# A change to a kernel

A Trainium2 kernel in Tile. Each change is traced through the code before it is run; then its result is given, and at the end why.

## The inputs

From the reference program:

~~~python
D_MODEL = 1024
BATCH = 1
SEQ = 2048
DEPTH = 1
CHUNK = 64
N_LEFT_CHUNKS = 8
HEAD_DIM = 64
D_ATT = 3 * D_MODEL // 8
D_RET = 3 * D_MODEL // 8
D_CONV = D_MODEL - D_ATT - D_RET
D_MIX = D_ATT + D_CONV + D_RET
H_ATT = D_ATT // HEAD_DIM
H_RET = D_RET // HEAD_DIM
CONV_K = 31
REL_CLIP = 128
D_FF = 4 * D_MODEL
D_PLE = 256
ROPE_THETA = 10000.0
EPS = 1e-6
SPLIT_SIZES = [D_ATT, D_ATT, D_ATT, 2 * D_CONV, D_RET, D_RET, D_RET, D_RET]
D_IN = sum(SPLIT_SIZES)
kernel_name = "hymba_style_chunk_causal_hybrid_trunk"
_first_inputs = setup_inputs
_narrow_inputs = setup_inputs
~~~

The reference program's inputs, by name, type and shape:

~~~text
x: float32 [1, 2048, 1024]
p: float32 [1, 1, 2048, 256]
norm_mix_g: float32 [1, 1024]
w_in: float32 [1, 1024, 3200]
qn_g: float32 [1, 64]
kn_g: float32 [1, 64]
rel_bias: float32 [1, 6, 257]
conv_w: float32 [1, 31, 256]
conv_b: float32 [1, 256]
conv_ln_g: float32 [1, 256]
conv_ln_b: float32 [1, 256]
conv_pw_w: float32 [1, 256, 256]
conv_pw_b: float32 [1, 256]
ret_gn_g: float32 [1, 384]
w_o: float32 [1, 1024, 1024]
norm_ffn_g: float32 [1, 1024]
w1: float32 [1, 1024, 4096]
w2: float32 [1, 4096, 1024]
norm_ple_g: float32 [1, 1024]
w_pg: float32 [1, 1024, 1024]
w_ple: float32 [1, 256, 1024]
~~~

## The kernel

This version passes the check below. Parts that the changes do not touch are left out, as marked.

~~~python
import math
from contextlib import ExitStack
import numpy as np
import concourse.bass as bass
import concourse.tile as tile
from concourse import mybir
from concourse.masks import make_identity
from concourse._compat import with_exitstack
F32 = mybir.dt.float32
F32R = mybir.dt.float32r
AF = mybir.ActivationFunctionType
ALU = mybir.AluOpType
AX = mybir.AxisListType
P = 128
D = 1024
S = 2048
T = 512
NB = S // T
NT = T // P
KT = D // P
HD = 64
NH = 6
NPAIR = NH // 2
NTAP = 31
DC = 256
DFF = 4096
EPS = 1e-6
UNIT = 1024
HALF = 512
AHEAD = 1500
LATE = -2000
AT, RT = (2, 4, 6), (3, 5, 7)
@with_exitstack
def trunk(ctx, tc, a, out):
    nc = tc.nc
    V, A, G = nc.vector, nc.scalar, nc.gpsimd
    clk, posn = [0.0], [0.0]
    class PE:
        @staticmethod
        def matmul(o, x, y, start, stop):
            n = y.shape[-1]
            clk[0] += max(n, 256) / 2400.0 if y.dtype == F32R else max(4 * n, 512) / 2400.0
            tc.keep_in_program_order(nc.tensor.matmul(o, x, y, start=start, stop=stop))
        @staticmethod
        def transpose(o, x, i):
            clk[0] += 256 / 2400.0
            tc.keep_in_program_order(nc.tensor.transpose(o, x, i))
    cpool = ctx.enter_context(tc.tile_pool(name="const", bufs=1))
    sp = ctx.enter_context(tc.tile_pool(name="sp", bufs=1))
    ps = ctx.enter_context(tc.tile_pool(name="ps", bufs=1, space=bass.MemoryType.PSUM))
    def ctile(name, shape, src=None, dt=F32):
        t = cpool.tile(shape, dt, tag=name, name=name)
        if src is not None:
            nc.sync.dma_start(t, src)
        return t
    def stile(tag, bufs, shape, name=None, dt=F32):
        return sp.tile(list(shape), dt, tag=tag, name=name or tag, bufs=bufs)
    def rawt(name):
        return stile("raw", 2, [P, UNIT], name)
    def whalf(name):
        return stile("w", 9, [P, 2, HALF], name, F32R)
    def big(name, slot):
        return stile(f"big{slot}", 1, [P, 8, T], name, F32R)
    def anat(name):
        return stile("anat", 4, [P, 512], name)
    def rnat(name):
        return stile("rnat", 4, [P, 512], name)
    def etmp(name):
        return stile("et", 4, [P, 256], name)
    def tmp(name, n):
        return stile("t", 4, [P, n], name)
    def kv(name, shape=(P, 512), dt=F32):
        return stile("kv", 17, shape, name, dt)
    def cv(name, dt=F32, n=T):
        return stile("cv", 5, [P, n], name, dt)
    def accb():
        return ps.tile([P, 512], F32, tag="acc", name="acc", bufs=2)
    def sb2(name):
        return ps.tile([P, 1024], F32, tag="s", name=name, bufs=2)
    def rbank(name):
        return ps.tile([P, 512], F32, tag="r", name=name, bufs=1)
    def pob(name):
        return ps.tile([P, NT, P], F32, tag="po", name=name, bufs=1)
    def f(t):
        return t.bitcast(F32)
    cnt = [0]
    def wunit(src, n=HALF):
        r = []
        with tc.high_priority(offset=AHEAD):
            raw = rawt("raw")
            nc.sync.dma_start(raw[:, : 2 * n], src)
            for c in range(2):
                w = whalf("w")
                x = raw[:, c * n : c * n + n]
                A.activation(w[:, 0, :n], x, AF.Copy)
                cnt[0] += 1
                eng = G if cnt[0] % 2 else V
                eng.tensor_tensor(w[:, 1, :n], x, f(w[:, 0, :n]), ALU.subtract)
                r.append(w)
        return r
    def wnat(srcs, n=HALF):
        ws = [w for s in srcs for w in wunit(s, n)]
        return lambda k: (ws[k][:, 0, :n], ws[k][:, 1, :n])
    def wstat(src):
        ws = wunit(src)
        return lambda k: tuple(ws[k // 4][:, i, (k % 4) * P : (k % 4) * P + P] for i in range(2))
    def mm3(o, x, y, start, stop):
        PE.matmul(o, x[0], y[0], start=start, stop=False)
        PE.matmul(o, x[0], y[1], start=False, stop=False)
        PE.matmul(o, x[1], y[0], start=False, stop=stop)
    def cost(n):
        return 3 * n / 2400.0
    def mm3s(o, x, y, start, stop):
        c = cost(o.shape[-1]) / 3
        PE.matmul(o, x[0], y[0], start=start, stop=False)
        yield c
        PE.matmul(o, x[0], y[1], start=False, stop=False)
        yield c
        PE.matmul(o, x[1], y[0], start=False, stop=stop)
    def gemm(items, nk, lag, lhs, rhs, n, evac):
        items = list(items)
        banks = {}
        for step in range((len(items) - 1) * lag + nk):
            for i, it in enumerate(items):
                k = step - i * lag
                if 0 <= k < nk:
                    if k == 0:
                        banks[i] = accb()
                    yield from mm3s(banks[i][:, :n], lhs(it, k), rhs(it, k), k == 0, k == nk - 1)
                    if k == nk - 1:
                        evac(it, banks.pop(i))
                    yield cost(n) / 3
    def tok(xh, xl, k0=0):
        return lambda t, k: (xh[:, k0 + k, t * P : t * P + P], xl[:, k0 + k, t * P : t * P + P])
    def stationary(w, nk, hi, lo, o):
        for k in range(nk):
            mm3(o, w(k), (hi(k), lo(k)), k == 0, k == nk - 1)
    def rstd(o, var, n):
        G.tensor_tensor(o, var, nhalf[:, :n], ALU.pow)
    def split_tr(b, hi, lo, scale):
        A.activation(hi, b, AF.Copy, scale=scale)
        V.scalar_tensor_tensor(lo, b, scale, f(hi), ALU.mult, ALU.subtract)
    def stat_steps(w, nk, hi, lo, o, n):
        for k in range(nk):
            yield from mm3s(o, w(k), (hi(k), lo(k)), k == 0, k == nk - 1)
            yield cost(n) / 3
    def sumsq(halves, junk, ss, t):
        for j in range(2):
            A.activation(junk[j], halves[j], AF.Square, scale=1.0 / 32.0, accum_out=ss[:, 2 * t + j : 2 * t + j + 1])
    def meansq(ss, c=0, n=NT):
        v = ss[:, : 2 * NT].rearrange("p (t j) -> p t j", j=2)[:, c : c + n]
        o = ss[:, 2 * NT + c : 2 * NT + c + n]
        V.scalar_tensor_tensor(o, v[:, :, 1], EPS, v[:, :, 0], ALU.add, ALU.add)
        return o
    def norm_tr(h, gidx, c, j, hi, lo):
        b = sb2("ntr")
        x = slice(c * 256, c * 256 + 256)
        for k in range(4):
            for i in range(2):
                PE.transpose(b[:, k * 256 + i * P : k * 256 + i * P + P], h[2 * c + i][j][:, k * P : k * P + P], ident)
        for k in range(4):
            g = ng[:, gidx, 4 * j + k : 4 * j + k + 1]
            split_tr(b[:, k * 256 : k * 256 + 256], hi[:, 4 * j + k, x], lo[:, 4 * j + k, x], g)
    def hstats(h, ss, t):
        junk = [tmp("junk", 512) for _ in range(2)]
        A.activation(junk[0], h[t][0], AF.Square, scale=1.0 / 32.0, accum_out=ss[:, 2 * t : 2 * t + 1])
        V.tensor_tensor_reduce(junk[1], h[t][1], h[t][1], 1.0 / D, 0.0, ALU.mult, ALU.add, ss[:, 2 * t + 1 : 2 * t + 2])
    cur = {}
    W = dict(qk=0.5, qs=1.5, st=2.6, ss=0.3, ts=1.3, vo=1.2, oo=1.2, r1=1.6, r2=1.2, r3=1.0, r4=3.0, c1=3.0, c2=1.0, c3=0.6)
    NFH = 3
    def xnorm(blk):
        xh, xl = big("xh", 0), big("xl", 1)
        cur["x"] = xh, xl
        tk = slice(blk * T, blk * T + T)
        ss = stile("xss", 1, [P, 40])
        def stats(t):
            x = [(anat if blk else rnat)("xs") for _ in range(2)]
            with tc.high_priority(offset=AHEAD):
                for j in range(2):
                    nc.sync.dma_start(x[j], a["x"][blk * T + t * P : blk * T + t * P + P, j * 512 : j * 512 + 512])
            sumsq(x, x, ss, t)
        for k in range(KT):
            raw = anat("xraw")
            with tc.high_priority(offset=AHEAD):
                nc.sync.dma_start(raw, a["xT"][k][:, tk])
            split_tr(raw, xh[:, k], xl[:, k], ng[:, 0, k : k + 1])
            yield
        for t in range(NT):
            stats(t)
            yield
        r = ss[:, 12:16]
        rstd(r, meansq(ss), NT)
        rk = ss[:, 16:40].rearrange("p (t n) -> p t n", n=NH)
        V.tensor_tensor(rk, kdec.unsqueeze(1).to_broadcast([P, NT, NH]),
                        r.unsqueeze(2).to_broadcast([P, NT, NH]), ALU.mult)
        cur["r"], cur["rk"] = r, rk
        yield
    def rbcast():
        b = rbank("rb")
        for t in range(NT):
            PE.transpose(b[:, t * P : t * P + P], cur["r"][:, t : t + 1].to_broadcast([P, P]), ident)
        R = cv("R")
        A.activation(R, b[:, :T], AF.Copy)
        return R
    def conv_proj(blk):
        xh, xl = cur["x"]
        hi, lo = (lambda k: xh[:, k]), (lambda k: xl[:, k])
        gls = []
        def sigmoid(b):
            sig = tmp("sig", T)
            V.tensor_tensor(sig, b, cur["R"], ALU.mult)
            A.activation(sig, sig, AF.Sigmoid)
            G.tensor_tensor(sig, sig, cur["R"], ALU.mult)
            return sig
        def glu(c, b, sig):
            gl = cv("gl", n=T + NTAP - 1)
            V.tensor_copy(gl[:, : NTAP - 1], hist[:, c])
            V.tensor_tensor(gl[:, NTAP - 1 :], b, sig, ALU.mult)
            V.tensor_copy(hist[:, c], gl[:, T:])
            gls.append(gl)
        if blk == 0:
            ss = [sb2("cvp") for _ in range(2)]
            bs = [s[:, i * 512 : i * 512 + 512] for s in ss for i in range(2)]
            for i in range(4):
                if i == 3:
                    cur["R"] = rbcast()
                yield from stat_steps(cur["w"][i], KT, hi, lo, bs[i], T)
            for c in range(2):
                glu(c, bs[2 * c + 1], sigmoid(bs[2 * c]))
        else:
            for c in range(2):
                if c == 0:
                    cur["R"] = rbcast()
                b = accb()
                yield from stat_steps(wstat(a["wc"][2 * c]), KT, hi, lo, b, T)
                sig = sigmoid(b)
                b = accb()
                yield from stat_steps(wstat(a["wc"][2 * c + 1]), KT, hi, lo, b, T)
                glu(c, b, sig)
        ys = []
        with tc.high_priority(offset=LATE):
            for c in range(2):
                gl = gls[c]
                y = cv("y")
                V.tensor_scalar(y, gl[:, :T], cw[:, c, 0:1], cvec[:, 0, c : c + 1], ALU.mult, ALU.add)
                for j in range(1, NTAP):
                    V.scalar_tensor_tensor(y, gl[:, j : j + T], cw[:, c, j : j + 1], y, ALU.mult, ALU.add)
                ys.append(y)
        cur["ys"] = ys
    def load_pw():
        cur["pw"] = pww = ctile("pww", [P, 2, 2 * DC], dt=F32R)
        raw = tmp("pwraw", 512)
        nc.sync.dma_start(raw, a["pw"])
        A.activation(pww[:, 0], raw, AF.Copy)
        V.tensor_tensor(pww[:, 1], raw, f(pww[:, 0]), ALU.subtract)
        yield
    def conv_mix():
        ys, pww = cur["ys"], cur["pw"]
        mh, ml = mix()
# ... lines 260 to 301 left out
    def att_proj(p):
        xh, xl = cur["x"]
        r = cur["r"]
        nats = [None] * NT
        v = kv("v", (P, NT, P))
        cur["an", p], cur["v", p] = nats, v
        def evac(t, b):
            n = anat("an")
            raw, sq = etmp("qk"), etmp("sq")
            rt = r[:, t : t + 1]
            A.activation(raw, b[:, :256], AF.Copy, scale=rt)
            A.activation(v[:, t], b[:, 256:384], AF.Copy, scale=rt)
            A.activation(sq, raw, AF.Square)
            ss = stile("ass", 4, [P, 12])
            V.tensor_reduce(ss[:, 0:4], sq.rearrange("p (g d) -> p g d", d=HD), AX.X, ALU.add)
            V.tensor_scalar(ss[:, 4:8], ss[:, 0:4], 1.0 / HD, EPS, ALU.mult, ALU.add)
            rstd(ss[:, 8:12], ss[:, 4:8], 4)
            G.tensor_tensor(n.rearrange("p (g r d) -> p g r d", r=2, d=HD),
                            raw.rearrange("p (g d) -> p g d", d=HD).unsqueeze(2).to_broadcast([P, 4, 2, HD]),
                            ss[:, 8:12].unsqueeze(2).unsqueeze(3).to_broadcast([P, 4, 2, HD]), ALU.mult)
            nats[t] = n
        rhs = wnat(a["wa"][p], 384)
        yield from gemm(range(NT), KT, 4, tok(xh, xl), lambda t, k: rhs(k), 384, evac)
    def mix():
        if "m" not in cur:
            cur["m"] = big("mh", 2), big("ml", 3)
        return cur["m"]
    def att_mix(p):
        nats, v = cur["an", p], cur["v", p]
# ... lines 331 to 356 left out
        def scores(t, h):
# ... lines 358 to 374 left out
            return s, pt, c0 // P, n // P
        def trans(t, h, s, pt, g0, nch):
            n = nch * P
            for c in range(nch):
                PE.transpose(s[:, c * P : c * P + P], pt[:, c * P : c * P + P], ident)
            pT = tmp("pT", 640)
            if h == 0:
                A.activation(pT[:, :n], s[:, :n], AF.Copy)
            else:
                V.tensor_copy(pT[:, :n], s[:, :n])
            return pT
        def values(t, h, pT, g0, nch):
            hr = slice(h * HD, h * HD + HD)
            for c in range(nch):
                g = g0 + c
                vv = vprev[:, g] if g < 4 else v[:, g - 4]
                PE.matmul(po[:, t, hr], pT[:, c * P : c * P + P], vv[:, hr], start=(c == 0), stop=(c == nch - 1))
                yield 0
        th = [(t, h) for t in range(NT) for h in range(2)]
        sc, rdy, pv = {}, {}, None
        for i in range(2):
            sc[i] = scores(*th[i])
            rdy[i] = clk[0] + W["st"]
            yield W["ss"]
        for i in range(8):
            yield rdy[i] - clk[0]
# ... lines 401 to 414 left out
        mh, ml = mix()
# ... lines 416 to 426 left out
    def ret_proj(blk, p):
        xh, xl = cur["x"]
# ... lines 429 to 434 left out
        nats = [None] * NT
        cur["rn", p] = nats
        def evac(t, b):
            n = rnat("rn")
            raw, rb = etmp("rqk"), etmp("rb")
            rt = r[:, t : t + 1]
            A.activation(raw, b[:, :256], AF.Copy, scale=rt)
            for h in range(2):
                x = slice(256 + h * HD, 256 + h * HD + HD)
                A.activation(n[:, x], b[:, x], AF.Copy, scale=rk[:, t, 2 * p + h : 2 * p + h + 1])
            A.activation(n[:, 384:], b[:, 384:], AF.Copy, scale=rt)
            bc = lambda x, m: x.unsqueeze(1).to_broadcast([P, m, 32])
            r4 = raw.rearrange("p (g s d) -> p g s d", s=2, d=32)
            b4 = rb.rearrange("p (g s d) -> p g s d", s=2, d=32)
            V.tensor_tensor(b4[:, :, 0], r4[:, :, 1], bc(cs[:, t, 32:64], 4), ALU.mult)
            V.tensor_tensor(b4[:, :, 1], r4[:, :, 0], bc(cs[:, t, 64:], 4), ALU.mult)
            V.tensor_tensor(n[:, :256].rearrange("p (g d) -> p g d", d=32), raw.rearrange("p (g d) -> p g d", d=32),
                            bc(cs[:, t, :32], 8), ALU.mult)
            G.tensor_tensor(n[:, :256], n[:, :256], rb, ALU.add)
            nats[t] = n
        rhs = wnat(a["wr"][p])
        yield from gemm(range(NT), KT, 4, tok(xh, xl), lambda t, k: rhs(k), 512, evac)
    def ret_mix(p):
        nats = cur["rn", p]
        o = stile("ro", 1, [P, NT, P])
        for t in range(NT):
            A.activation(nats[t][:, 384:], nats[t][:, 384:], AF.Silu)
        for t in range(NT):
            n = nats[t]
            s = rbank("rs")
            for j in range(2):
                PE.transpose(s[:, j * P : j * P + P], n[:, j * P : j * P + P], ident)
            kT = stile("rk", 1, [P, P])
            at = stile("rat", 1, [P, 256])
            qT = stile("rq", 1, [P, P])
            A.activation(kT, s[:, P:256], AF.Copy)
            for h in range(2):
                hr = slice(h * HD, h * HD + HD)
                V.tensor_copy(qz[hr, h], s[hr, :P])
            A.activation(qT, s[:, :P], AF.Copy)
            yield W["r1"]
            PE.matmul(s[:, 256:], kT, qz.rearrange("p h n -> p (h n)"), start=True, stop=True)
            yield 0
            PE.matmul(s[:, P:256], n[:, P : 2 * P], n[:, 256:384], start=True, stop=True)
            V.tensor_tensor(at, s[:, 256:], rmask[:, 2 * p : 2 * p + 2].rearrange("p h n -> p (h n)"), ALU.mult)
            yield W["r2"]
            PE.matmul(s[:, :P], qT, st[p], start=True, stop=False)
            yield 0
            for h in range(2):
                hr = slice(h * HD, h * HD + HD)
                PE.matmul(s[:, hr], at[:, h * P : h * P + P], n[:, 256 + h * HD : 256 + h * HD + HD],
                          start=False, stop=(h == 1))
                yield 0
            A.activation(o[:, t], s[:, :P], AF.Copy)
            for h in range(2):
                hr = slice(h * HD, h * HD + HD)
                V.scalar_tensor_tensor(st[p][hr, hr], st[p][hr, hr], gstate[hr, p : p + 1],
                                       s[hr, P + h * HD : P + h * HD + HD], ALU.mult, ALU.add)
            g6 = stile("g6", 2, [P, 20])
            for h in range(2):
                V.bn_stats(g6[:, 6 * h : 6 * h + 6], o[:, t, h * HD : h * HD + HD])
                V.bn_aggr(g6[:, 12 + 2 * h : 14 + 2 * h], g6[:, 6 * h : 6 * h + 6])
            gv = g6[:, 12:16].rearrange("p (h c) -> p h c", c=2)[:, :, 1]
            V.tensor_tensor(g6[:, 16:18], gv, geps[:, 2 * p : 2 * p + 2], ALU.add)
            rstd(g6[:, 18:20], g6[:, 16:18], 2)
            for h in range(2):
                hr = slice(h * HD, h * HD + HD)
                V.tensor_scalar(o[:, t, hr], o[:, t, hr], g6[:, 12 + 2 * h : 13 + 2 * h], None, ALU.subtract)
            o3 = o[:, t].rearrange("p (h d) -> p h d", d=HD)
            G.tensor_tensor(o3, o3, g6[:, 18:20].unsqueeze(2).to_broadcast([P, 2, HD]), ALU.mult)
            G.tensor_tensor(o[:, t], o[:, t], n[:, 384:], ALU.mult)
            yield W["r3"]
        yield W["r4"]
        mh, ml = mix()
        b = rbank("roT")
        for t in range(NT):
            PE.transpose(b[:, t * P : t * P + P], o[:, t], ident)
        split_tr(b, mh[:, RT[p]], ml[:, RT[p]], gng[:, p : p + 1])
        yield 0
    def wo_a(blk):
        mh, ml = mix()
        h = [[None, None] for _ in range(NT)]
        cur["h"] = h
        def evac(it, b):
            t, half = it
            V.tensor_tensor(h[t][half], h[t][half], b, ALU.add)
        for half in range(2):
            rhs = wnat([a["w_o"][half][u] for u in range(3)])
            with tc.high_priority(offset=AHEAD):
                for t in range(NT):
                    h[t][half] = kv("h")
                    nc.sync.dma_start(h[t][half], a["x"][blk * T + t * P : blk * T + t * P + P, half * 512 : half * 512 + 512])
            yield from gemm([(t, half) for t in range(NT)], 6, 3, lambda it, k: tok(mh, ml)(it[0], k),
                            lambda it, k: rhs(k), 512, evac)
    def wo_b():
        mh, ml = mix()
        h = cur["h"]
        def evac(it, b):
            t, half = it
            V.tensor_tensor(h[t][half], h[t][half], b, ALU.add)
        rhs = [wnat([a["w_o"][half][3]]) for half in range(2)]
        yield from gemm([(t, half) for t in range(NT) for half in range(2)], 2, 1,
                        lambda it, k: tok(mh, ml, 6)(it[0], k), lambda it, k: rhs[it[1]](k), 512, evac)
        del cur["m"]
    def norm2():
        h = cur["h"]
        xh, xl = big("xh", 0), big("xl", 1)
        cur["x2"] = xh, xl
        for c in range(2):
            for j in range(2):
                norm_tr(h, 1, c, j, xh, xl)
                yield 0
    def norm2_stats():
        ss = stile("nss", 1, [P, 16])
        cur["r2"] = ss[:, 12:16]
        for t in range(NT):
            hstats(cur["h"], ss, t)
            yield
        V.reciprocal(ss[:, 12:16], meansq(ss))
        yield
    def ffn_act(hid, j, b, x):
        r = tmp("r", T)
        s = tmp("sqr", T)
        A.activation(r[:, x], b, AF.Relu)
        G.tensor_tensor(s[:, x], r[:, x], r[:, x], ALU.mult)
        A.activation(hid[:, j, x], r[:, x], AF.Square)
        V.tensor_tensor(hid[:, 4 + j, x], s[:, x], f(hid[:, j, x]), ALU.subtract)
    def ffn1(g):
        hid = big("hid", 2 + g % 2)
        cur["hid", g] = hid
        js = list(range(4))
        if g == 0:
            ws = [wstat(a["w1"][j]) for j in range(NFH)]
            for c in range(2):
                x = slice(c * 256, c * 256 + 256)
                for j in range(NFH):
                    b = accb()
                    for k in range(KT):
                        xh, xl = cur["x2"]
                        yield from mm3s(b[:, :256], ws[j](k), (xh[:, k, x], xl[:, k, x]), k == 0, k == KT - 1)
                        yield cost(256) / 3
                    ffn_act(hid, j, b[:, :256], x)
            js = js[NFH:]
        xh, xl = cur["x2"]
        for j in js:
            b = accb()
            yield from stat_steps(wstat(a["w1"][4 * g + j]), KT, lambda k: xh[:, k], lambda k: xl[:, k], b, T)
            ffn_act(hid, j, b, slice(0, T))
    def ffn2(g, last):
        h, hid = cur["h"], cur["hid", g]
        lhs = lambda it, k: tuple(hid[:, 4 * i + k, it[0] * P : it[0] * P + P] for i in range(2))
        def evac(it, b):
            t, half = it
            V.scalar_tensor_tensor(h[t][half], b, cur["r2"][:, t : t + 1], h[t][half], ALU.mult, ALU.add)
        src = a["w2"][g]
        if last:
            rhs = [wnat(src[half]) for half in range(2)]
            yield from gemm([(t, half) for t in range(NT) for half in range(2)], 4, 4, lhs,
                            lambda it, k: rhs[it[1]](k), 512, evac)
        else:
            for half in range(2):
                rhs = wnat(src[half])
                yield from gemm([(t, half) for t in range(NT)], 4, 4, lhs, lambda it, k: rhs(k), 512, evac)
    def late(slots):
        h = cur["h"]
        xh, xl = big("xh", slots[0]), big("xl", slots[1])
        cur["x3"] = xh, xl
        ss = stile("nss", 1, [P, 16])
        for c in range(2):
            for j in range(2):
                norm_tr(h, 2, c, j, xh, xl)
                yield
        for t in range(NT):
            hstats(h, ss, t)
            yield
        rstd(ss[:, 12:16], meansq(ss), NT)
        cur["r3"] = ss[:, 12:16]
        yield
    def gate(blk, half):
        xh, xl = cur["x3"]
        h = cur["h"]
        b0 = blk * T
        if half == 0:
            pt = []
            with tc.high_priority(offset=AHEAD):
                for k in range(2):
                    raw = tmp("praw", T)
                    nc.sync.dma_start(raw, a["pT"][k][:, b0 : b0 + T])
                    ph, pl = f(anat("ph")).bitcast(F32R), f(anat("pl")).bitcast(F32R)
                    A.activation(ph, raw, AF.Copy)
                    G.tensor_tensor(pl, raw, f(ph), ALU.subtract)
                    pt.append((ph, pl))
            cur["pt"] = pt
        pt = cur["pt"]
        w = wnat([a["w_ple"][half]])
        emb = []
        for t in range(NT):
            if t % 2 == 0:
                s = sb2("ple")
            o = s[:, (t % 2) * 512 : (t % 2) * 512 + 512]
            x = slice(t * P, t * P + P)
            for k in range(2):
                yield from mm3s(o, (pt[k][0][:, x], pt[k][1][:, x]), w(k), k == 0, k == 1)
                yield cost(512) / 3
            emb.append(o)
        sl = slice(half * 512, half * 512 + 512)
        def evac(t, b):
            gt = tmp("gate", 512)
            A.activation(gt, b, AF.Sigmoid, scale=cur["r3"][:, t : t + 1])
            V.tensor_tensor(gt, gt, emb[t], ALU.mult)
            G.tensor_tensor(h[t][half], h[t][half], gt, ALU.add)
            nc.sync.dma_start(out[b0 + t * P : b0 + t * P + P, sl], h[t][half])
        rhs = wnat(a["w_pg"][half])
        yield from gemm(range(NT), KT, 4, tok(xh, xl), lambda t, k: rhs(k), 512, evac)
    kvc = [(None, None)] * NPAIR
    ng_ = DFF // 512
    segs, start = [], {}
    total = [0.0]
    def seg(name, gen, c):
        start[name] = (total[0], c)
        segs.append(gen)
        total[0] += c
    cP, cA = 32 * cost(512), 32 * cost(384)
    for b in range(NB):
# ... lines 659 to 668 left out
        for g in range(ng_):
            if g + 1 < ng_:
                seg(("g1", b, g + 1), lambda g=g: ffn1(g + 1), cP)
            seg(("g2", b, g), lambda b=b, g=g: ffn2(g, g == ng_ - 1 and b == NB - 1), cP)
    for half in range(2):
        seg(("gate", NB - 1, half), lambda half=half: gate(NB - 1, half), cP + 8 * cost(512))
    tasks = []
    AS, RS, CS, CE, RE = 0.25, 0.1, 0.3, 0.3, 0.6
    def at(name, frac):
        s, c = start[name]
        return s + frac * c
    def spread(n, t0, t1):
        return [t0 + (t1 - t0) * i / (n - 1) for i in range(n)]
    def place(gen, ts):
        tasks.append([ts, gen, None])
    chains = [[], []]
    def chain(i, gen, start, end):
        chains[i].append([start, end, gen, None, 0.0])
    L = NB - 1
    place(load_pw, [at(("ap", 0, 0), 0.5)])
    for b in range(NB):
        if b:
            place(lambda b=b: xnorm(b), spread(13, at(("g2", b - 1, 6), 0.05), at(("g2", b - 1, 7), 0.8)))
            place(lambda: late((2, 3)), spread(9, at(("conv", b), 0.02), at(("conv", b), 0.95)))
        if b:
            chain(1, conv_mix, at(("ap", b, 0), CS), at(("ap", b, 1), CE))
        for p in range(NPAIR):
            nxt = ("rp", b, p + 1) if p < 2 else ("wob", b)
            chain(0, lambda p=p: att_mix(p), at(("rp", b, p), AS), at(nxt, 0.0))
            chain(1, lambda p=p: ret_mix(p), at(("ap", b, p + 1), RS) if p < 2 else at(("woa", b), RS / 2),
                  at(nxt, RE if p < 2 else 0.0))
            if b == 0 and p == 0:
                chain(1, conv_mix, at(("ap", b, 1), 0.5), at(("rp", b, 2), 0.5))
        place(norm2, [at(("wob", b), 0.7), at(("wob", b), 0.82), at(("g1", b, 0), 0.005), at(("g1", b, 0), 0.05)])
        place(norm2_stats, spread(5, at(("g1", b, 0), 0.6), at(("g1", b, 1), 0.7)))
    place(lambda: late((0, 1)), [at(("g2", L, 7), x) for x in (0.6, 0.75)]
          + spread(7, at(("gate", L, 0), 0.005), at(("gate", L, 0), 0.12)))
    def advance(pos):
        posn[0] = pos
        for t in list(tasks):
            while t[0] and t[0][0] <= pos:
                t[0].pop(0)
                if t[2] is None:
                    t[2] = t[1]()
                next(t[2], None)
            if not t[0]:
                for _ in t[2]:
                    pass
                tasks.remove(t)
        for c in chains:
            while c and c[0][0] <= pos:
                t = c[0]
                if t[1] > pos and clk[0] < t[4]:
                    break
                if t[3] is None:
                    t[3] = t[2]()
                try:
                    t[4] = clk[0] + next(t[3]) + 0.01
                except StopIteration:
                    c.pop(0)
    with tc.high_priority(offset=AHEAD):
        ng = ctile("ng", [P, 3, KT], a["norm_g"])
        ident = ctile("ident", [P, P])
        make_identity(nc, ident)
        nhalf = ctile("nhalf", [P, 4])
        G.memset(nhalf, -0.5)
        kdec = ctile("kdec", [P, NH], a["kdec"])
    cur["w"] = [wstat(a["wc"][0])]
    first = xnorm(0)
    for k in range(KT):
        next(first)
        if k == 3:
            cur["w"].append(wstat(a["wc"][1]))
    cur["w"] += [wstat(a["wc"][i]) for i in (2, 3)]
    for _ in first:
# ... lines 744 to 787 left out
def _layout(i):
# ... lines 789 to 794 left out
    win = i["w_in"][0]
    def units(cols, nu):
        n = cols.shape[1]
        nk = cols.shape[0] // (nu * P)
        return cols.reshape(nu, nk, P, n).transpose(0, 2, 1, 3).reshape(nu, P, nk * n)
    def pair(offs, p):
        return np.concatenate([win[:, f + p * P : f + p * P + P] for f in offs], axis=1)
    o["wa"] = c(np.stack([units(pair((0, 384, 768), p), 4) for p in range(NPAIR)]))
    o["wr"] = c(np.stack([units(pair((1664, 2048, 2432, 2816), p), 4) for p in range(NPAIR)]))
    o["wc"] = c(np.concatenate([units(win[:, f : f + P], 1) for f in (1408, 1152, 1536, 1280)]))
    o["pw"] = c(units(i["conv_pw_w"][0], 1)[0])
    wo = i["w_o"][0].reshape(8, P, D)[[3, 4, 0, 5, 1, 6, 2, 7]].reshape(D, D)
    o["w_o"] = c(np.stack([units(wo[:, f : f + 512], 4) for f in (0, 512)]))
    w1 = i["w1"][0]
    o["w1"] = c(np.concatenate([units(w1[:, f : f + P], 1) for f in range(0, DFF, P)]))
    w2 = i["w2"][0]
    o["w2"] = c(np.stack([np.stack([units(w2[g * 512 : g * 512 + 512, f : f + 512], 2) for f in (0, 512)]) for g in range(8)]))
    o["w_pg"] = c(np.stack([units(i["w_pg"][0][:, f : f + 512], 4) for f in (0, 512)]))
    o["w_ple"] = c(np.concatenate([units(i["w_ple"][0][:, f : f + 512], 1) for f in (0, 512)]))
    q = np.arange(P)[:, None]
    j = np.arange(640)[None, :]
    rel = np.clip(512 + q - j, -128, 128) + 128
    dead = ((q < 64) & (j >= 576)) | ((q >= 64) & (j < 64))
    o["bias"] = c(np.where(dead[None], np.float32(-1e30), i["rel_bias"][0][:, rel]))
    o["qn_g"] = c(np.tile(i["qn_g"][0], 2)[:, None])
    o["kn_g"] = c(np.tile(i["kn_g"][0], 2)[:, None])
# ... lines 821 to 825 left out
def kernel(**inputs):
    import concourse.bacc as _bacc
    from concourse.bass_utils import run_bass_kernel_spmd as _run
    nc = _bacc.Bacc("TRN2", target_bir_lowering=False, num_devices=1)
    arrays, aps = {}, {}
    for name, arr in _layout({k: np.asarray(v) for k, v in inputs.items()}).items():
        arr = np.ascontiguousarray(arr)
        arrays[f"in_{name}_dram"] = arr
        aps[name] = nc.dram_tensor(f"in_{name}_dram", arr.shape, mybir.dt.from_np(arr.dtype), kind="ExternalInput").ap()
    o = nc.dram_tensor("out_0_dram", (S, D), F32, kind="ExternalOutput").ap()
    with tile.TileContext(nc) as tc:
        trunk(tc, aps, o)
    r = _run(nc, [arrays], core_ids=[0])
    return r.results[0]["out_0_dram"].reshape(1, S, D)
~~~

## The check

Each version is built for the chip and then run in the instruction-level simulator with its race detector on. The run must end, and the outputs must be finite and agree with the reference within bounds. A version can fail by a data race, a semaphore race, a deadlock, NaN or inf, wrong values, a read of memory that it has not written, or a refusal by the build. The simulator fills memory that was never written with NaN and refuses most reads of bytes that still belong to an earlier tile. Tile gives a tile its slot at its first write; tiles of one tag take their slots in the order in which the code first writes them, while other ready work may be reordered; a deadlock over slots is found when the kernel is built.

## Change 1, to the kernel above

~~~diff
--- before.py
+++ after.py
@@ -30,6 +30,7 @@
 AHEAD = 1500
 LATE = -2000
 AT, RT = (2, 4, 6), (3, 5, 7)
+WOA = [(j, k) for ks in ((0, 1, 2, 3), (4, 5)) for j in range(2) for k in ks] + [(j, k) for j in range(2, KT) for k in range(6)]
 @with_exitstack
 def trunk(ctx, tc, a, out):
     nc = tc.nc
@@ -104,12 +105,16 @@
     def wstat(src):
         ws = wunit(src)
         return lambda k: tuple(ws[k // 4][:, i, (k % 4) * P : (k % 4) * P + P] for i in range(2))
-    def mm3(o, x, y, start, stop):
-        PE.matmul(o, x[0], y[0], start=start, stop=False)
-        PE.matmul(o, x[0], y[1], start=False, stop=False)
-        PE.matmul(o, x[1], y[0], start=False, stop=stop)
     def cost(n):
         return 3 * n / 2400.0
+    def stream(units):
+        got = {}
+        def blk(i):
+            if i // 8 not in got:
+                got.clear()
+                got[i // 8] = wunit(units[i // 8])
+            return tuple(got[i // 8][i % 8 // 4][:, s, (i % 4) * P : (i % 4) * P + P] for s in range(2))
+        return blk
     def mm3s(o, x, y, start, stop):
         c = cost(o.shape[-1]) / 3
         PE.matmul(o, x[0], y[0], start=start, stop=False)
@@ -132,9 +137,6 @@
                     yield cost(n) / 3
     def tok(xh, xl, k0=0):
         return lambda t, k: (xh[:, k0 + k, t * P : t * P + P], xl[:, k0 + k, t * P : t * P + P])
-    def stationary(w, nk, hi, lo, o):
-        for k in range(nk):
-            mm3(o, w(k), (hi(k), lo(k)), k == 0, k == nk - 1)
     def rstd(o, var, n):
         G.tensor_tensor(o, var, nhalf[:, :n], ALU.pow)
     def split_tr(b, hi, lo, scale):
@@ -152,22 +154,26 @@
         o = ss[:, 2 * NT + c : 2 * NT + c + n]
         V.scalar_tensor_tensor(o, v[:, :, 1], EPS, v[:, :, 0], ALU.add, ALU.add)
         return o
-    def norm_tr(h, gidx, c, j, hi, lo):
-        b = sb2("ntr")
-        x = slice(c * 256, c * 256 + 256)
-        for k in range(4):
-            for i in range(2):
-                PE.transpose(b[:, k * 256 + i * P : k * 256 + i * P + P], h[2 * c + i][j][:, k * P : k * P + P], ident)
-        for k in range(4):
-            g = ng[:, gidx, 4 * j + k : 4 * j + k + 1]
-            split_tr(b[:, k * 256 : k * 256 + 256], hi[:, 4 * j + k, x], lo[:, 4 * j + k, x], g)
-    def hstats(h, ss, t):
-        junk = [tmp("junk", 512) for _ in range(2)]
-        A.activation(junk[0], h[t][0], AF.Square, scale=1.0 / 32.0, accum_out=ss[:, 2 * t : 2 * t + 1])
-        V.tensor_tensor_reduce(junk[1], h[t][1], h[t][1], 1.0 / D, 0.0, ALU.mult, ALU.add, ss[:, 2 * t + 1 : 2 * t + 2])
+    def rms_split(j, gidx, x, sq):
+        h = cur["h"][j]
+        g = ng[:, gidx, j : j + 1]
+        A.activation(x[0][:, j], h, AF.Copy, scale=g)
+        eng = G if j % 2 else V
+        eng.scalar_tensor_tensor(x[1][:, j], h, g, f(x[0][:, j]), ALU.mult, ALU.subtract)
+        if j == 0:
+            A.activation(sq, h, AF.Square)
+        else:
+            q = tmp("q", T)
+            A.activation(q, h, AF.Square)
+            G.tensor_tensor(sq, sq, q, ALU.add)
+    def rms_rstd(sq, r):
+        b = rbank("ms")
+        PE.matmul(b, ones, sq, start=True, stop=True)
+        V.tensor_scalar(r, b, 1.0 / D, EPS, ALU.mult, ALU.add)
+        G.tensor_tensor(r, r, nhalf[:, 0:1].to_broadcast([P, T]), ALU.pow)
+        return r
     cur = {}
     W = dict(qk=0.5, qs=1.5, st=2.6, ss=0.3, ts=1.3, vo=1.2, oo=1.2, r1=1.6, r2=1.2, r3=1.0, r4=3.0, c1=3.0, c2=1.0, c3=0.6)
-    NFH = 3
     def xnorm(blk):
         xh, xl = big("xh", 0), big("xl", 1)
         cur["x"] = xh, xl
@@ -389,7 +395,7 @@
                 g = g0 + c
                 vv = vprev[:, g] if g < 4 else v[:, g - 4]
                 PE.matmul(po[:, t, hr], pT[:, c * P : c * P + P], vv[:, hr], start=(c == 0), stop=(c == nch - 1))
-                yield 0
+            yield 0
         th = [(t, h) for t in range(NT) for h in range(2)]
         sc, rdy, pv = {}, {}, None
         for i in range(2):
@@ -451,14 +457,17 @@
             V.tensor_tensor(n[:, :256].rearrange("p (g d) -> p g d", d=32), raw.rearrange("p (g d) -> p g d", d=32),
                             bc(cs[:, t, :32], 8), ALU.mult)
             G.tensor_tensor(n[:, :256], n[:, :256], rb, ALU.add)
+            e = etmp("e")[:, :P]
+            A.activation(e, n[:, 384:], AF.Exp, scale=-1.0)
+            V.tensor_scalar(e, e, 1.0, None, ALU.add)
+            V.reciprocal(e, e)
+            G.tensor_tensor(n[:, 384:], n[:, 384:], e, ALU.mult)
             nats[t] = n
         rhs = wnat(a["wr"][p])
         yield from gemm(range(NT), KT, 4, tok(xh, xl), lambda t, k: rhs(k), 512, evac)
     def ret_mix(p):
         nats = cur["rn", p]
         o = stile("ro", 1, [P, NT, P])
-        for t in range(NT):
-            A.activation(nats[t][:, 384:], nats[t][:, 384:], AF.Silu)
         for t in range(NT):
             n = nats[t]
             s = rbank("rs")
@@ -513,139 +522,109 @@
         yield 0
     def wo_a(blk):
         mh, ml = mix()
-        h = [[None, None] for _ in range(NT)]
-        cur["h"] = h
-        def evac(it, b):
-            t, half = it
-            V.tensor_tensor(h[t][half], h[t][half], b, ALU.add)
-        for half in range(2):
-            rhs = wnat([a["w_o"][half][u] for u in range(3)])
-            with tc.high_priority(offset=AHEAD):
-                for t in range(NT):
-                    h[t][half] = kv("h")
-                    nc.sync.dma_start(h[t][half], a["x"][blk * T + t * P : blk * T + t * P + P, half * 512 : half * 512 + 512])
-            yield from gemm([(t, half) for t in range(NT)], 6, 3, lambda it, k: tok(mh, ml)(it[0], k),
-                            lambda it, k: rhs(k), 512, evac)
+        tk = slice(blk * T, blk * T + T)
+        h = cur["h"] = [kv("h") for _ in range(KT)]
+        with tc.high_priority(offset=AHEAD):
+            for j in range(KT):
+                nc.sync.dma_start(h[j], a["xT"][j][:, tk])
+        w = stream(a["w_oa"])
+        banks = {}
+        for i, (j, k) in enumerate(WOA):
+            if k == 0:
+                banks[j] = accb()
+            yield from mm3s(banks[j], w(i), (mh[:, k], ml[:, k]), k == 0, k == 5)
+            if k == 5:
+                V.tensor_tensor(h[j], h[j], banks.pop(j), ALU.add)
+            yield cost(T) / 3
     def wo_b():
         mh, ml = mix()
         h = cur["h"]
-        def evac(it, b):
-            t, half = it
-            V.tensor_tensor(h[t][half], h[t][half], b, ALU.add)
-        rhs = [wnat([a["w_o"][half][3]]) for half in range(2)]
-        yield from gemm([(t, half) for t in range(NT) for half in range(2)], 2, 1,
-                        lambda it, k: tok(mh, ml, 6)(it[0], k), lambda it, k: rhs[it[1]](k), 512, evac)
+        x = cur["x2"] = big("xh", 0), big("xl", 1)
+        sq = cur["sq"] = stile("ro", 1, [P, T], "sq")
+        w = stream(a["w_ob"])
+        for j in range(KT):
+            b = accb()
+            for k in range(2):
+                yield from mm3s(b, w(2 * j + k), (mh[:, 6 + k], ml[:, 6 + k]), k == 0, k == 1)
+                if k == 1:
+                    V.tensor_tensor(h[j], h[j], b, ALU.add)
+                    rms_split(j, 1, x, sq)
+                yield cost(T) / 3
         del cur["m"]
     def norm2():
-        h = cur["h"]
-        xh, xl = big("xh", 0), big("xl", 1)
-        cur["x2"] = xh, xl
-        for c in range(2):
-            for j in range(2):
-                norm_tr(h, 1, c, j, xh, xl)
-                yield 0
-    def norm2_stats():
-        ss = stile("nss", 1, [P, 16])
-        cur["r2"] = ss[:, 12:16]
-        for t in range(NT):
-            hstats(cur["h"], ss, t)
-            yield
-        V.reciprocal(ss[:, 12:16], meansq(ss))
+        cur["r2"] = rms_rstd(cur["sq"], cv("r2"))
         yield
-    def ffn_act(hid, j, b, x):
-        r = tmp("r", T)
-        s = tmp("sqr", T)
-        A.activation(r[:, x], b, AF.Relu)
-        G.tensor_tensor(s[:, x], r[:, x], r[:, x], ALU.mult)
-        A.activation(hid[:, j, x], r[:, x], AF.Square)
-        V.tensor_tensor(hid[:, 4 + j, x], s[:, x], f(hid[:, j, x]), ALU.subtract)
     def ffn1(g):
-        hid = big("hid", 2 + g % 2)
-        cur["hid", g] = hid
-        js = list(range(4))
-        if g == 0:
-            ws = [wstat(a["w1"][j]) for j in range(NFH)]
-            for c in range(2):
-                x = slice(c * 256, c * 256 + 256)
-                for j in range(NFH):
-                    b = accb()
-                    for k in range(KT):
-                        xh, xl = cur["x2"]
-                        yield from mm3s(b[:, :256], ws[j](k), (xh[:, k, x], xl[:, k, x]), k == 0, k == KT - 1)
-                        yield cost(256) / 3
-                    ffn_act(hid, j, b[:, :256], x)
-            js = js[NFH:]
+        hid = cur["hid", g] = big("hid", 2 + g % 2)
         xh, xl = cur["x2"]
-        for j in js:
+        for j in range(4):
             b = accb()
             yield from stat_steps(wstat(a["w1"][4 * g + j]), KT, lambda k: xh[:, k], lambda k: xl[:, k], b, T)
-            ffn_act(hid, j, b, slice(0, T))
+            r = tmp("r", T)
+            s = tmp("s", T)
+            V.scalar_tensor_tensor(r, b, 0.0, cur["r2"], ALU.max, ALU.mult)
+            G.tensor_tensor(s, r, r, ALU.mult)
+            A.activation(hid[:, j], r, AF.Square)
+            V.tensor_tensor(hid[:, 4 + j], s, f(hid[:, j]), ALU.subtract)
     def ffn2(g, last):
         h, hid = cur["h"], cur["hid", g]
-        lhs = lambda it, k: tuple(hid[:, 4 * i + k, it[0] * P : it[0] * P + P] for i in range(2))
-        def evac(it, b):
-            t, half = it
-            V.scalar_tensor_tensor(h[t][half], b, cur["r2"][:, t : t + 1], h[t][half], ALU.mult, ALU.add)
-        src = a["w2"][g]
         if last:
-            rhs = [wnat(src[half]) for half in range(2)]
-            yield from gemm([(t, half) for t in range(NT) for half in range(2)], 4, 4, lhs,
-                            lambda it, k: rhs[it[1]](k), 512, evac)
-        else:
-            for half in range(2):
-                rhs = wnat(src[half])
-                yield from gemm([(t, half) for t in range(NT)], 4, 4, lhs, lambda it, k: rhs(k), 512, evac)
-    def late(slots):
-        h = cur["h"]
-        xh, xl = big("xh", slots[0]), big("xl", slots[1])
-        cur["x3"] = xh, xl
-        ss = stile("nss", 1, [P, 16])
-        for c in range(2):
-            for j in range(2):
-                norm_tr(h, 2, c, j, xh, xl)
-                yield
-        for t in range(NT):
-            hstats(h, ss, t)
+            x = cur["x3"] = big("xh", 0), big("xl", 1)
+            sq = cur["sq"] = stile("ro", 1, [P, T], "sq")
+        w = stream(a["w2"][g])
+        for j in range(KT):
+            b = accb()
+            for k in range(4):
+                yield from mm3s(b, w(4 * j + k), (hid[:, k], hid[:, 4 + k]), k == 0, k == 3)
+                if k == 3:
+                    V.tensor_tensor(h[j], h[j], b, ALU.add)
+                    if last:
+                        rms_split(j, 2, x, sq)
+                yield cost(T) / 3
+    def late():
+        x = cur["x3"] = big("xh", 2), big("xl", 3)
+        sq = cur["sq"] = stile("ro", 1, [P, T], "sq")
+        for j in range(KT):
+            rms_split(j, 2, x, sq)
             yield
-        rstd(ss[:, 12:16], meansq(ss), NT)
-        cur["r3"] = ss[:, 12:16]
+    def late_rstd():
+        cur["r3"] = rms_rstd(cur["sq"], kv("r3"))
         yield
     def gate(blk, half):
         xh, xl = cur["x3"]
         h = cur["h"]
-        b0 = blk * T
+        tk = slice(blk * T, blk * T + T)
         if half == 0:
-            pt = []
+            pt = cur["pt"] = []
             with tc.high_priority(offset=AHEAD):
                 for k in range(2):
                     raw = tmp("praw", T)
-                    nc.sync.dma_start(raw, a["pT"][k][:, b0 : b0 + T])
+                    nc.sync.dma_start(raw, a["pT"][k][:, tk])
                     ph, pl = f(anat("ph")).bitcast(F32R), f(anat("pl")).bitcast(F32R)
                     A.activation(ph, raw, AF.Copy)
                     G.tensor_tensor(pl, raw, f(ph), ALU.subtract)
                     pt.append((ph, pl))
-            cur["pt"] = pt
         pt = cur["pt"]
-        w = wnat([a["w_ple"][half]])
-        emb = []
-        for t in range(NT):
-            if t % 2 == 0:
+        w = stream(a["w_g"][half])
+        for i in range(4):
+            j = 4 * half + i
+            if i % 2 == 0:
                 s = sb2("ple")
-            o = s[:, (t % 2) * 512 : (t % 2) * 512 + 512]
-            x = slice(t * P, t * P + P)
+            e = s[:, i % 2 * T : i % 2 * T + T]
             for k in range(2):
-                yield from mm3s(o, (pt[k][0][:, x], pt[k][1][:, x]), w(k), k == 0, k == 1)
-                yield cost(512) / 3
-            emb.append(o)
-        sl = slice(half * 512, half * 512 + 512)
-        def evac(t, b):
-            gt = tmp("gate", 512)
-            A.activation(gt, b, AF.Sigmoid, scale=cur["r3"][:, t : t + 1])
-            V.tensor_tensor(gt, gt, emb[t], ALU.mult)
-            G.tensor_tensor(h[t][half], h[t][half], gt, ALU.add)
-            nc.sync.dma_start(out[b0 + t * P : b0 + t * P + P, sl], h[t][half])
-        rhs = wnat(a["w_pg"][half])
-        yield from gemm(range(NT), KT, 4, tok(xh, xl), lambda t, k: rhs(k), 512, evac)
+                yield from mm3s(e, w(10 * i + k), pt[k], k == 0, k == 1)
+                yield cost(T) / 3
+            b = accb()
+            for k in range(KT):
+                yield from mm3s(b, w(10 * i + 2 + k), (xh[:, k], xl[:, k]), k == 0, k == KT - 1)
+                if k == KT - 1:
+                    gt = tmp("gate", T)
+                    V.tensor_tensor(gt, b, cur["r3"], ALU.mult)
+                    A.activation(gt, gt, AF.Sigmoid)
+                    V.tensor_tensor(gt, gt, e, ALU.mult)
+                    G.tensor_tensor(h[j], h[j], gt, ALU.add)
+                    nc.sync.dma_start(out[j * P : j * P + P, tk], h[j])
+                yield cost(T) / 3
     kvc = [(None, None)] * NPAIR
     ng_ = DFF // 512
     segs, start = [], {}
@@ -673,7 +652,7 @@
     for half in range(2):
         seg(("gate", NB - 1, half), lambda half=half: gate(NB - 1, half), cP + 8 * cost(512))
     tasks = []
-    AS, RS, CS, CE, RE = 0.25, 0.1, 0.3, 0.3, 0.6
+    AS, RS, RT0, CS, CE, RE, LE, NE = 0.25, 0.1, 0.03, 0.4, 0.3, 0.95, 0.5, 0.12
     def at(name, frac):
         s, c = start[name]
         return s + frac * c
@@ -689,20 +668,19 @@
     for b in range(NB):
         if b:
             place(lambda b=b: xnorm(b), spread(13, at(("g2", b - 1, 6), 0.05), at(("g2", b - 1, 7), 0.8)))
-            place(lambda: late((2, 3)), spread(9, at(("conv", b), 0.02), at(("conv", b), 0.95)))
+            place(late, spread(8, at(("conv", b), 0.01), at(("conv", b), LE)))
+            place(late_rstd, [at(("conv", b), 0.8)])
         if b:
             chain(1, conv_mix, at(("ap", b, 0), CS), at(("ap", b, 1), CE))
         for p in range(NPAIR):
             nxt = ("rp", b, p + 1) if p < 2 else ("wob", b)
             chain(0, lambda p=p: att_mix(p), at(("rp", b, p), AS), at(nxt, 0.0))
-            chain(1, lambda p=p: ret_mix(p), at(("ap", b, p + 1), RS) if p < 2 else at(("woa", b), RS / 2),
+            chain(1, lambda p=p: ret_mix(p), at(("ap", b, p + 1), RS) if p < 2 else at(("woa", b), RT0),
                   at(nxt, RE if p < 2 else 0.0))
             if b == 0 and p == 0:
                 chain(1, conv_mix, at(("ap", b, 1), 0.5), at(("rp", b, 2), 0.5))
-        place(norm2, [at(("wob", b), 0.7), at(("wob", b), 0.82), at(("g1", b, 0), 0.005), at(("g1", b, 0), 0.05)])
-        place(norm2_stats, spread(5, at(("g1", b, 0), 0.6), at(("g1", b, 1), 0.7)))
-    place(lambda: late((0, 1)), [at(("g2", L, 7), x) for x in (0.6, 0.75)]
-          + spread(7, at(("gate", L, 0), 0.005), at(("gate", L, 0), 0.12)))
+        place(norm2, [at(("g1", b, 0), NE)])
+    place(late_rstd, [at(("gate", L, 0), NE)])
     def advance(pos):
         posn[0] = pos
         for t in list(tasks):
@@ -723,13 +701,16 @@
                 if t[3] is None:
                     t[3] = t[2]()
                 try:
-                    t[4] = clk[0] + next(t[3]) + 0.01
+                    d = next(t[3])
+                    t[4] = clk[0] + d + 0.01
                 except StopIteration:
                     c.pop(0)
     with tc.high_priority(offset=AHEAD):
         ng = ctile("ng", [P, 3, KT], a["norm_g"])
         ident = ctile("ident", [P, P])
         make_identity(nc, ident)
+        ones = ctile("ones", [P, P])
+        G.memset(ones, 1.0)
         nhalf = ctile("nhalf", [P, 4])
         G.memset(nhalf, -0.5)
         kdec = ctile("kdec", [P, NH], a["kdec"])
@@ -804,13 +785,17 @@
     o["wc"] = c(np.concatenate([units(win[:, f : f + P], 1) for f in (1408, 1152, 1536, 1280)]))
     o["pw"] = c(units(i["conv_pw_w"][0], 1)[0])
     wo = i["w_o"][0].reshape(8, P, D)[[3, 4, 0, 5, 1, 6, 2, 7]].reshape(D, D)
-    o["w_o"] = c(np.stack([units(wo[:, f : f + 512], 4) for f in (0, 512)]))
+    def blocks(w, order):
+        b = [w[k * P : k * P + P, j * P : j * P + P] for j, k in order]
+        return np.concatenate(b, axis=1).reshape(P, -1, 8 * P).transpose(1, 0, 2)
+    o["w_oa"] = c(blocks(wo, WOA))
+    o["w_ob"] = c(blocks(wo, [(j, k) for j in range(KT) for k in (6, 7)]))
     w1 = i["w1"][0]
     o["w1"] = c(np.concatenate([units(w1[:, f : f + P], 1) for f in range(0, DFF, P)]))
     w2 = i["w2"][0]
-    o["w2"] = c(np.stack([np.stack([units(w2[g * 512 : g * 512 + 512, f : f + 512], 2) for f in (0, 512)]) for g in range(8)]))
-    o["w_pg"] = c(np.stack([units(i["w_pg"][0][:, f : f + 512], 4) for f in (0, 512)]))
-    o["w_ple"] = c(np.concatenate([units(i["w_ple"][0][:, f : f + 512], 1) for f in (0, 512)]))
+    o["w2"] = c(np.stack([blocks(w2, [(j, 4 * g + k) for j in range(KT) for k in range(4)]) for g in range(8)]))
+    wg = np.concatenate([i["w_ple"][0], i["w_pg"][0]], axis=0)
+    o["w_g"] = c(np.stack([blocks(wg, [(4 * f + j, k) for j in range(4) for k in range(10)]) for f in range(2)]))
     q = np.arange(P)[:, None]
     j = np.arange(640)[None, :]
     rel = np.clip(512 + q - j, -128, 128) + 128
@@ -832,8 +817,8 @@
         arr = np.ascontiguousarray(arr)
         arrays[f"in_{name}_dram"] = arr
         aps[name] = nc.dram_tensor(f"in_{name}_dram", arr.shape, mybir.dt.from_np(arr.dtype), kind="ExternalInput").ap()
-    o = nc.dram_tensor("out_0_dram", (S, D), F32, kind="ExternalOutput").ap()
+    o = nc.dram_tensor("out_0_dram", (D, S), F32, kind="ExternalOutput").ap()
     with tile.TileContext(nc) as tc:
         trunk(tc, aps, o)
     r = _run(nc, [arrays], core_ids=[0])
-    return r.results[0]["out_0_dram"].reshape(1, S, D)
+    return np.ascontiguousarray(r.results[0]["out_0_dram"].T).reshape(1, S, D)
~~~

### Trace

1. Hunks in order.
   - `WOA`: 48 pairs (j,k).
   - `mm3` and `stationary` go; `stream` arrives (tag "w", `wunit`).
   - `norm_tr`/`hstats` give way to `rms_split`/`rms_rstd` (tags "t", "r", and `sq` on "ro").
   - `values` yields once per call.
   - `ret_proj` computes silu through Exp and a reciprocal ("et").
   - `wo_a`, `wo_b`, `ffn1`, `ffn2`, `late`, `gate` keep h as [feature, token].
   - `r2` goes to "cv", `r3` to "kv".
   - The timing constants and placements change; `ones` is added.
   - `_layout` weights are cut in blocks; the output is (D,S), transposed on the host.

2. Weights. `blocks(w, WOA)` concatenates 48 blocks to [128,6144], then `reshape(P, -1, 1024).transpose(1, 0, 2)` gives (6,128,1024), so `units[i // 8]` is one [128,1024] source that fits `raw`.
   - Trip i=0: unit 0, half 0, columns 0:128. i=13: unit 1, index 5, half 1, columns 128:256. i=47: unit 5, half 1, columns 384:512. Each equals the packing position.
   - `w_ob` has 16 blocks (2 units), `w2[g]` 32 (4), `w_g[half]` 40 (5); the indices `2*j+k`, `4*j+k` and `10*i+k` reach 15, 31 and 39. The layouts agree.

3. Orientation. A block is w[k rows, j columns], so as stationary it gives `lhsT.T @ rhs` = [128 features, 512 tokens], added to `h[j]` loaded from `a["xT"][j][:, tk]`. The row permutation of `wo` is kept, and `mh` indices 0..5 and 6,7 are used as before. `w2` row block 4g+k meets `hid[:, k]`, made from `w1` chunk 4g+k. In `wg`, rows 0..255 are ple (k=0,1) and the rest pg (2+k). Output `out[j*P.., tk]` is undone by `.T`.

4. Does `wo_a` mix accumulation groups? It opens j=0, then j=1 before j=0 ends: two `accb()` tiles, tag "acc", 2 bufs, each a whole 2 KiB bank. The Trainium skill says that a starting matmul clears written bits only in its own bank and quadrants, so the groups stay apart. j=2 starts after both are evacuated in code order. No third bank is needed at once.

5. Are `mh[:, 4]` and `[:, 5]` written before `wo_a` reads them? `ret_mix(1)` is forced to its end when pos reaches rp 2 at RE=0.95, before the woa segment; `att_mix(1)` by rp 2 at 0.0. Column 7 comes from `ret_mix(2)`, forced at wob 0.0. The writes precede the reads in code.

6. RE=0.95 and the four "rnat" slots: could `evac(0)` of pair 2 need a slot whose old tile still has later PE reads? The gemm has 32 units; evac 0 comes at unit 12 of `ret_proj(2)`, about 7.7 µs in. `ret_mix(1)` starts at ap 2, 0.1 (1.5 µs of 15.4), and one t costs 1.6+1.2+1.0 plus four short yields, about 5 µs. Thus t=0 is emitted some 15 µs ahead of evac 0, and t=1..3 likewise lead their evacs (units 20, 28, 32). For b=0, `conv_mix` sits between on the chain, but `ret_mix(0)` starts at ap 1, 0.1, leaving more than a segment. The deadline does not bind.

7. "ro", one slot: `o` of `ret_mix(2)` finishes its transposes at wob 0.0; `sq` is first written in `wo_b` afterwards and last read in `norm2` at g1 0.12. `late` writes the next `sq` in conv b, read at 0.8, before `ret_mix(0)` begins at ap 1. In the last block `ffn2(7)` writes it and `late_rstd` reads it at gate 0.12. One live tile at a time.

8. `cur["r2"]`: `norm2` runs at 0.12 of g1 0; the first read is after j=0, at 0.25. `cur["r3"]`: conv 0.8, or gate 0.12 against the first use at 0.25 (10 of 40 units). Both are written before they are read. On "cv", `r2` appears when R, gl and y are past, and dies in g1 7, before the next conv needs all five. `late_rstd` therefore takes "kv" for `r3`.

9. "kv", 17 slots: eight `h` tiles are now loaded at woa start rather than four and four. Might `h` stall weight loads while `att_mix(2)` still holds tiles? Its own kv allocations are partly left out. If a slot is short, the last `h` waits for `att_mix(2)`, forced before wob; `h[7]` is first read at the end of woa, and wob's j=1 is the first to need its bank, after that forcing. Weight loads are other ready work and may be scheduled past. No cycle shows in the printed lines.

10. "big" slots. `x2` takes 0,1 in `wo_b`, after ap and rp read x; `xnorm` of the next block begins in g2 6, after g1 7. `x3` of the last block takes 0,1 in g2 7, when x2 is finished and hid 7 sits in slot 3. `late` takes 2,3 after g2 7.

11. Arithmetic. `ones` x `sq` sums squares over partitions and spreads the sum to all; eight j were added before, so times 1/D plus EPS, to the power -0.5, is the rstd per token. The feature gain g is per partition, a legal [P,1]. In `ffn1`, max(b,0)*rstd squared equals the old relu² times rstd², and the add is plain. `gate` multiplies b by `r3`, then sigmoid, times e. Silu as x/(1+exp(-x)) is right; exp overflows only below about -88, which projections of normalised rows would hardly reach.

12. Operands. `rms_split` on gpsimd: h, g and x are all SBUF, no PSUM. The V ops with b or e have one PSUM input each. `pow` on gpsimd with a broadcast of `nhalf` has the form of `rstd`. Whether gpsimd takes `scalar_tensor_tensor`, the Trainium skill does not say; its listed PSUM ban is respected. `ones` is memset on gpsimd before its matmul. SBUF grows by 512 B for `ones` and loses "nss"; the total cannot be formed.

13. Removed names: `mm3` was printed only inside `stationary`; `stationary`, `norm_tr`, `hstats` and `NFH` have no remaining printed use. Lines of conv_mix and scores are left out, so this rests on the printed ones.

14. "t", four slots: `sig` stays live across a conv projection while `late` takes `q` tiles one at a time; three slots remain. "et" takes raw, rb, e in first-write order within four. "w" needs two halves per stream of nine slots.

15. Weighing: no fault is established. The riskiest new access is the single "ro" tile shared by `o` and `sq`, closed by `ret_mix(2)` being forced at `at(nxt, ... 0.0)` of wob. Remaining doubt lies in the early `h` slots (a deadlock) and the gpsimd operand (a refusal). The expected outcome is a pass.

Verdict before the run: it passes the check (chance of passing: 77 in 100).

### Result

The version was refused by the build.

~~~text
ValueError: I-2704: Engine Pool is invalid for TensorScalarPtr instruction. Must be DVE. A scalar_tensor_tensor runs only on the Vector engine (DVE), and the compiler refuses the program. Use nc.vector.scalar_tensor_tensor
  line 822, in kernel: trunk(tc, aps, o)
  line 745, in trunk: for c in gen():
  line 551, in wo_b: rms_split(j, 1, x, sq)
  line 162, in rms_split: eng.scalar_tensor_tensor(x[1][:, j], h, g, f(x[0][:, j]), ALU.mult, ALU.subtract)
~~~

## Trying a fix

The build refuses a `scalar_tensor_tensor` on Pool, since that instruction, `TensorScalarPtr`, runs only on DVE. Line 162 is the call in `rms_split`; line 551 is its call from `wo_b`. The change's line `eng = G if j % 2 else V` selects gpsimd for odd `j`. Thus `j` 0 takes V and passes, and `j` 1 of the first `wo_b` is the first refused. Step 12 left this question open. `late` and the last `ffn2` share the helper, so each would meet it in four of its eight trips. The repair is to issue the same multiply and subtract on the Vector engine for every `j`, as `split_tr` does. The one helper mends all three callers. The `eng` line in `wunit` may stay: it issues `tensor_tensor`. No other printed gpsimd call uses the refused instruction.

~~~diff
--- before.py
+++ after.py
@@ -159,6 +159,5 @@
         g = ng[:, gidx, j : j + 1]
         A.activation(x[0][:, j], h, AF.Copy, scale=g)
-        eng = G if j % 2 else V
-        eng.scalar_tensor_tensor(x[1][:, j], h, g, f(x[0][:, j]), ALU.mult, ALU.subtract)
+        V.scalar_tensor_tensor(x[1][:, j], h, g, f(x[0][:, j]), ALU.mult, ALU.subtract)
         if j == 0:
             A.activation(sq, h, AF.Square)
~~~

The patched call gives all eight `j` the engine that the message demands, with unchanged operands and values. It adds no tile and no byte; four instructions per call series move to V, whose order Tile still guards. The build stopped in the first `wo_b`, so later code is untried: the eight early `h` tiles on "kv", the shared "ro" slot and the total space could still hide a fault. The recounted lifetimes favour a pass. Chance of passing: 82 in 100.

The patched version deadlocked.

~~~text
DeadlockException: Deadlock detected!
Tile bias_7023 (needed by I-7024, InstDMACopy from kernel.py::359) is waiting for a slot of tag 'bias' (without tag= or offset=, a tile's tag is its name) of pool 'sp' (bufs=2); all of that tag's slots are held by bias_6306, bias_6308.
Tile cs_11864 (needed by I-11865, InstDMACopy from kernel.py::438) is waiting for a slot of tag 'cs' (without tag= or offset=, a tile's tag is its name) of pool 'sp' (bufs=1); all of that tag's slots are held by cs_6158.
Tile r3_5442 (needed by I-5445, InstTensorScalarPtr from kernel.py::171) is waiting for a slot of tag 'kv' of pool 'sp' (bufs=17); all of that tag's slots are held by h_2288, h_2289, h_2290, h_2291, h_2292, h_2293, h_2294, h_2295, k_1319, k_1344, k_2044, k_2071, k_655, k_682, v_1648, v_383, v_885.
[cut]
~~~

### A second try, on top of the first

The first fault is gone; a deadlock that it hid now shows. The third entry decides: `r3_5442` needs "kv" for line 171, the `tensor_scalar` in `rms_rstd`. The 17 holders are eight `h`, six `k` and three `v`. The first `late_rstd` runs in conv 1. The `k` and `v` tiles are likely carried into block 1 through `kvc`. The `h` tiles stay until `gate` outputs them, and `gate` needs `r3`: a cycle. The change's `kv("r3")` asks for an eighteenth slot. The `bias` and `cs` waits likely follow from it; the list is cut. The repair tried here keeps `r3` without a new slot. Its own `sq` is dead after the `ones` matmul and has the size and dtype of `r3`, so it can hold the result. `r2` on "cv" is in no printed wait and stays.

~~~diff
--- before.py
+++ after.py
@@ -588,5 +588,5 @@
             yield
     def late_rstd():
-        cur["r3"] = rms_rstd(cur["sq"], kv("r3"))
+        cur["r3"] = rms_rstd(cur["sq"], cur["sq"])
         yield
     def gate(blk, half):
~~~

"kv" returns to exactly 17 tiles, and no space is added. Tile makes the `tensor_scalar` write of `sq` wait for the matmul that reads it. The new risk is that "ro" stays held through both `gate` calls. Its next user is `ret_mix(0)` at 0.1 of ap 1, likely after them, since `x3` shares slots 2 and 3 with `mh` and `ml`. The segment order is left out, and later phases are untried, so some doubt remains. Chance of passing: 80 in 100.

The patched version passed the check.

The run confirms that the refusal and the deadlock are gone on this build; the patched version was not run on a chip. The first try said that the recounted lifetimes favour a pass, but it gave no count for "kv" that included `r3`, and the run that followed deadlocked on that tile. The second patch cures the slot cycle and keeps the change: `sq` is overwritten after its matmul. It gives up the early release of "ro", which now stays held through `gate`. Putting `r3` on "cv", which carries `r2`, was not tried. That `kvc` holds the `k` and `v` tiles, and where `gate` falls, were guesses at left-out lines.

## Why change 1 failed

The deciding rule of the first fault comes from the message: `scalar_tensor_tensor` runs only on the Vector engine. Operand memory plays no part, since `h`, `g` and both halves of `x` are in SBUF. Before the change the printed lines kept the instruction on `V`, in `split_tr` and elsewhere.

The second fault has a rule of its own: a tile gets its slot at its first write, and a slot comes free only after the last use of its old tile. A tile that must be written before a holder's last use therefore needs a slot that does not depend on that holder. Before the change the scale lay in `ss`, on the tag "nss", so `late` asked nothing of "kv" while `h` was live.

The trace in hindsight. Step 12 met the place of the first fault, left open whether gpsimd takes the instruction, and turned to the PSUM ban, which is a different rule. Step 15 kept it only as a remaining doubt. It called the shared "ro" tile the riskiest access, but neither fault lay there, and its deadlock doubt named the early `h` slots without the write of `r3`. Its expected pass was wrong.

The printed kernel gave a warning. Before the change every printed `scalar_tensor_tensor` (`split_tr`, `meansq`, the conv taps, the state update in `ret_mix`, `ffn2`) is on `V`. Where work is alternated, in `wunit`, the operation is `tensor_tensor`, and every other printed call on `G` is `tensor_tensor` or `memset`. That habit is evidence, not proof.

Step 8 sent `r3` to "kv" after weighing "cv" alone, and step 9 weighed the eight `h` on "kv" without adding `r3` to them. Its "No cycle shows in the printed lines" looked at the loads of `h`, not at the later write of `r3`. The printed lines show that `gate` reads both `r3` and `h`; the full count of holders rests partly on left-out lines, which was a reason to keep a new long-lived tile off that tag. The patched version does so.

Step 6 miscounts slightly: within a step of `gemm` the older item comes first, so the four evacuations come at units 11, 19, 27 and 32, not 12, 20, 28 and 32. The first is about 7.0 µs in, which leaves its conclusion standing. The 10 of 40 units in step 8 hold.

To carry over. When a change moves an instruction to another engine, or alternates engines by index, check that this exact instruction is allowed there, separately from its operands' memory. When it puts a new tile on a shared tag, count the tiles live at its first write, and ask whether any of them can be released without it.
